# A change to a kernel

A Trainium2 kernel in raw Bass. Each change is traced through the code before it is run; then its result is given, and at the end why.

## The inputs

From the reference program:

~~~python
D_MODEL = 1024
BATCH = 1
SEQ = 256
DEPTH = 1
D_MIX = 2 * D_MODEL
ATTN_WIDTH = D_MIX // 2
SB_HEAD_DIM = 64
SB_HEADS = ATTN_WIDTH // SB_HEAD_DIM
SB_BLOCK = 128
SSD_WIDTH = D_MIX - ATTN_WIDTH
SSD_HEAD_DIM = 64
SSD_HEADS = SSD_WIDTH // SSD_HEAD_DIM
SSD_GROUPS = 2
SSD_STATE = 128
SSD_CONV_K = 4
SSD_CHUNK = 128
SSD_CONV_CH = SSD_WIDTH + 2 * SSD_GROUPS * SSD_STATE
IN_SPLITS = (ATTN_WIDTH, ATTN_WIDTH, ATTN_WIDTH, SSD_WIDTH, SSD_WIDTH,
             SSD_GROUPS * SSD_STATE, SSD_GROUPS * SSD_STATE, SSD_HEADS)
D_IN = sum(IN_SPLITS)
MEM_LEN = 256
XA_HEADS = 4
XA_HEAD_DIM = D_MODEL // XA_HEADS
D_FF = 2816
EPS = 1e-6
D_CONV = 512
CONV_GROUPS = 8
CONV_WIDTH = 3
HG_HEADS = 4
HG_KD = 128
HG_VD = 128
D_HG = HG_HEADS * HG_KD
D_MIX_2 = D_CONV + D_HG
D_IN_2 = 3 * D_CONV + 4 * D_HG
CHUNK = 32
PEER_HEADS = 8
N_KEYS = 128
N_EXPERTS = N_KEYS * N_KEYS
D_QUERY = 256
HALF_Q = D_QUERY // 2
PEER_TOPK = 16
TOKEN_BLOCK = 128
_drawn_inputs = setup_inputs
def setup_inputs(seed=0):
    out = dict(first_inputs(seed))
    for name, value in second_inputs(seed + 1).items():
        if name != "x":
            out[name + "_2"] = value
    return out
def setup_inputs(seed=0):
    import zlib
    import numpy as np
    out = dict(_drawn_inputs(seed))
    spreads = {}
    factors = {'ffn1_post_g': 3.427,
     'conv_b': 2.771,
     'ssd_norm_g': 3.692,
     'attn_norm_g': 3.743,
     'mix_post_g': 2.876,
     'xa_pre_g': 3.299,
     'xa_post_g': 3.294,
     'ffn2_pre_g': 11.729,
     'ffn2_post_g': 20.773,
     'norm_mix_2': 3.147,
     'conv_gain_2': 45.72,
     'hg_lb_logits_2': 8.0,
     'hg_gain_2': 22.562,
     'norm_ffn_2': 31.027,
     'norm_f_2': 7.709}
    for name, (base, spread) in spreads.items():
        noise = np.random.default_rng([zlib.crc32(name.encode()), seed]).standard_normal(out[name].shape)
        drawn = base * np.exp(spread * noise) if base else spread * noise
        out[name] = __import__('jax').numpy.asarray(drawn.astype(out[name].dtype))
    for name, factor in factors.items():
        out[name] = (out[name] * factor).astype(out[name].dtype)
    return out
~~~

## The kernel

This version passes the check below. Parts that the changes do not touch are left out, as marked.

~~~python
from contextlib import ExitStack
import numpy as np
import concourse.bass as bass
from concourse import mybir
F32 = mybir.dt.float32
F32R = mybir.dt.float32r
U32 = mybir.dt.uint32
BF16 = mybir.dt.bfloat16
ACT = mybir.ActivationFunctionType
ALU = mybir.AluOpType
AX_X = mybir.AxisListType.X
P = 128
SEQ = 256
TT = SEQ // P
D = 1024
KT = D // P
# ... lines 17 to 19 left out
EPS = 1e-6
BLK = 1024
SLOTS = 4
PB = 4
# ... lines 24 to 29 left out
BASE, N_BLOCKS = {}, 0
for _name, _n in STREAM:
    BASE[_name] = N_BLOCKS
    N_BLOCKS += _n
EVAC, N_EVAC = {}, 0
for _name, _n in (("kv0", 1), ("w_in", 11), ("kv1", 1), ("kv2", 1), ("kv3", 1), ("xa_q", 2), ("w_in_2", 7), ("peer_q", 4)):
    EVAC[_name] = N_EVAC
    N_EVAC += _n
POST_AT = [BASE["kv0"], BASE["kv3"], BASE["ffn2_up"], BASE["w_in_2"], N_BLOCKS]
GAIN_COL = {"mem": 0, "ffn1": 8, "mix": 16, "xa": 24, "ffn2": 32, "mix2": 40, "peer": 48,
            "attn": 56, "ssd": 64}
CONV_GAIN2, HG_GAIN, CONV_B, CONV_W, CONV_W2, LB = 72, 76, 77, 89, 137, 149
N_COLS = 157
# ... lines 43 to 49 left out
HG_CHUNK = 32
TAIL = 4
EPS_COL = 60
class Chain:
    def __init__(self, engine, semaphore):
        self.engine, self.semaphore, self.count = engine, semaphore, 0
        self.dyn, self.scale = None, 1
# ... lines 57 to 61 left out
        self.dyn, self.scale, self.began = dyn, each, self.count
    def leave(self, times):
        assert self.count - self.began == self.scale
        self.count, self.dyn, self.scale = self.began + times * self.scale, None, 1
def at(static, dyn=None, scale=1):
    return static if dyn is None else dyn * scale + static
def build(nc, stream, w_dt, cols, small_row, rows, x, mem, keys, out):
    ctx = ExitStack()
    B0 = 16512
    def sb(name, shape, kb, dt=F32):
        return nc.alloc_sbuf_tensor_at(name, shape, dt, offset=B0 + int(kb * KB))
    def sem(name):
        return ctx.enter_context(nc.semaphore(name))
    PS = ctx.enter_context(nc.psum_tensor("ps", [P, 4096], F32))
    PAIR = [PS[:, 0:1024], PS[:, 1024:2048]]
    ACC = PS[:, 2048:4096].rearrange("p (t n) -> p t n", t=TT)
    XT_PS = PS[:, 0:2048].rearrange("p (k t) -> p k t", k=KT)
# ... lines 79 to 82 left out
    XTH = sb("xT_high", [P, KT, SEQ], 48, F32R)
    XTL = sb("xT_low", [P, KT, SEQ], 56, F32R)
    KV_PAIR = [PAIR[1], PAIR[1], PAIR[0], PS[:, 2048:3072]]
    IDENT = sb("ident", [P, P], 64)
# ... lines 87 to 90 left out
    COLS = sb("cols", [P, N_COLS], 93)
    STAT = sb("stat", [P, 64], 93.75)
    XAK = sb("xa_kT", [P, 8, SEQ], 97)
    XAV = sb("xa_v", [P, 2, TT, 512], 105)
    HTH = sb("hT_high", [P, FFN_KT, SEQ], 113, F32R)
    HTL = sb("hT_low", [P, FFN_KT, SEQ], 135, F32R)
# ... lines 97 to 104 left out
    BEFORE = sb("before", [P, P], 95.5)
    CAP = sb("cap", [P, P], 96)
    SMALL = sb("small_row_sb", [P, 48], 96.5)
    R = sb("projections", [P, 11, 1024], 113)
# ... lines 109 to 124 left out
    F2, Q2, CG, HC, BG = (r2(n) for n in (0, 1, 4, 5, 6))
    G2, V2 = (R[:, n, :].rearrange("p (t n) -> p t n", t=TT) for n in (2, 3))
    U = sb("conv_u", [P, 4, SEQ], 141)
    Y = sb("conv_y", [P, 4, SEQ], 145)
    MS = sb("conv_ms", [P, 4, SEQ], 149)
    FG = sb("forget", [P, 4, SEQ], 153)
    KH = sb("hg_k", [P, 4, SEQ], 157)
    GC = sb("log_decay", [P, 4, SEQ], 161)
    EG = sb("exp_decay", [P, 4, SEQ], 165)
    KD = sb("k_dec", [P, 4, SEQ], 169)
    QD = sb("q_dec", [P, 4, SEQ], 173)
    KEN = sb("k_end", [P, 4, SEQ], 177)
# ... lines 137 to 142 stand in the diff
    LBS = sb("lower_bound", [P, 8, 4], 204)
    QP = R[:, 0:4, :].rearrange("p a (b t) -> p (a b) t", t=SEQ)
# ... lines 145 to 169 left out
    WDT = sb("w_dt_sb", [P, KT * 16], 201)
    WDTH = sb("w_dt_high", [P, KT * 16], 201.5, F32R)
# ... lines 172 to 177 stand in the diff
    LM = sb("decay", [P, 16, P], 101)
    XD = sb("xs_dt", [P, TT, D], 193)
# ... lines 180 to 188 left out
    def mixer_dst(n, dyn):
# ... lines 190 to 204 left out
    ident_zero, ident_ok = sem("ident_zero"), sem("ident_ok")
    act_chain, dve_chain = sem("act_chain"), sem("dve_chain")
    eps_ok, rms_ok, xn_ok = sem("eps_ok"), sem("rms_ok"), sem("xn_ok")
    xt_ps, xt_high, xt_low = sem("xT_psum"), sem("xT_high_done"), sem("xT_low_done")
    evac_a, evac_d = sem("evac_act"), sem("evac_dve")
# ... lines 210 to 225 left out
    hg_one, hg_ok = sem("hg_masks_one"), sem("hg_masks_ok")
    xs_sc, xs_max, xs_exp, xs_norm = sem("xa_scores"), sem("xa_max"), sem("xa_exp"), sem("xa_norm")
# ... lines 228 to 234 stand in the diff
        sem("key_scores_psum"), sem("key_scores_copied"), sem("hot_one"), sem("hot_ok"), sem("hot_used"))
    gd_ok, gexp_ok, route_ok, rt_ps, rt_ok = (sem("gate_diff"), sem("gate_exp"), sem("route_ok"), sem("routeT_psum"),
                                              sem("routeT_ok"))
    one1_ok, key1_ok, key2_ok, g_ps = sem("one_at_key1_ok"), sem("gate_at_key1_ok"), sem("one_at_key2_ok"), sem("gates_psum")
# ... lines 239 to 244 stand in the diff
    def _(sp):
        sp.dma_start(H[:, 0, :], x[0:P, :]).then_inc(x_in, 16)
        sp.dma_start(H[:, 1, :], x[P:SEQ, :]).then_inc(x1_in, 16)
        sp.dma_start(RING[:, 0, :], stream[0]).then_inc(loaded[0], 16)
        sp.dma_start(COLS[:], cols).then_inc(const_in, 16)
# ... lines 250 to 261 left out
        for tt in range(TT):
# ... lines 263 to 266 left out
    def _(pool):
        pool.memset(IDENT[:], 0.0).then_inc(ident_zero, 1)
        pool.wait_ge(ident_zero, 1)
        pool.affine_select(out=IDENT[:], in_=IDENT[:], compare_op=ALU.not_equal, fill=1.0, base=0,
                           pattern=[[-1, P]], channel_multiplier=1).then_inc(ident_ok, 1)
        pool.dma_start(ROWG[:], rows[0].partition_broadcast(P)).then_inc(row_in, 16)
        for mask in (UPTO, FROM, BEFORE, CAP, ONES):
            pool.memset(mask[:], 1.0).then_inc(masks_one, 1)
        pool.memset(FUTURE[:], 0.0).then_inc(masks_one, 1)
# ... lines 276 to 287 left out
        def ssd():
            pool.wait_ge(dt_d, 3)
            pool.wait_ge(conv_done, 12)
            def adt(tt):
                pool.tensor_tensor(AU[:], SS[:, 12, tt * 16:tt * 16 + 16].unsqueeze(2).to_broadcast([P, 16, P]),
                                   UPTO[:].unsqueeze(1).to_broadcast([P, 16, P]), ALU.mult).then_inc(au_ok, 1)
# ... lines 294 to 310 left out
        pool.memset(CHUNK_ON[:], 1.0).then_inc(hg_one, 1)
        pool.memset(ABD[:], 0.0).then_inc(hg_one, 1)
        pool.memset(GROUP64[:], 1.0 / 64).then_inc(hg_one, 1)
        pool.tensor_copy(IN_CHUNK[:], UPTO[:]).then_inc(hg_one, 1)
        pool.wait_ge(hg_one, 4)
        pool.memset(CHUNK_ON[:].rearrange("p (n c) -> p n c", c=HG_CHUNK)[:, :, 0:1], 0.0).then_inc(hg_ok, 1)
        pool.affine_select(out=IN_CHUNK[:], in_=IN_CHUNK[:], compare_op=ALU.is_ge, fill=0.0, base=0,
                           pattern=[[-HG_CHUNK, 4], [0, HG_CHUNK]], channel_multiplier=1).then_inc(hg_ok, 1)
        pool.affine_select(out=GROUP64[:], in_=GROUP64[:], compare_op=ALU.is_ge, fill=0.0, base=0,
                           pattern=[[-64, 2], [0, 64]], channel_multiplier=1).then_inc(hg_ok, 1)
# ... lines 321 to 326 stand in the diff
                  allow_small_or_imprecise_dtypes=True).then_inc(iota_ok, 1)
        pool.wait_ge(iota_ok, 1)
        pool.wait_ge(xn_ok, 18)
        pool.memset(GE[:, 105:, :], 1.0).then_inc(slots_one, 1)
        for tt in range(TT):
# ... lines 332 to 334 left out
            for p in range(2):
                pool.wait_ge(hot_one, 2 * tt + p + 1)
                hot = HOT[:, p, :, :].rearrange("p (h k) j -> p h k j", h=8)
                pool.tensor_tensor(hot, hot, TOP_ATF[:, tt, p:16:2, :].unsqueeze(2).to_broadcast([P, 8, 16, 16]),
# ... lines 339 to 348 left out
        product(2, late=False)
# ... lines 350 to 353 left out
        pool.dma_start(LAST_GAIN[:], rows[4].partition_broadcast(P)).then_inc(row_in, 16)
    @block.scalar
    def _(act):
        chain = Chain(act, act_chain)
        def split(n0, count, dyn=None):
            for n in range(n0, n0 + count):
                act.wait_ge(loaded[n % SLOTS], at(16 * (n // SLOTS + 1), dyn, 16 // SLOTS))
                if dyn is not None or n >= SLOTS:
                    act.wait_ge(w_used, at(n - SLOTS + 1, dyn))
                act.activation(WH[:, n % SLOTS, :], RING[:, n % SLOTS, :], ACT.Copy).then_inc(w_high, 1)
# ... lines 364 to 371 left out
        def pre_square(k, src, tt, groups=1):
            w, n = D // groups, tt * groups
            for g in range(groups):
                chain(act.activation(XN[:, tt, g * w:g * w + w], src[:, tt, g * w:g * w + w], ACT.Square,
                                     accum_out=STAT[:, n + g:n + g + 1]))
            act.activation(STAT[:, 4 + n:4 + n + groups], STAT[:, n:n + groups], ACT.Sqrt, scale=1.0 / w,
                           bias=STAT[:, EPS_COL:EPS_COL + 1]).then_inc(rms_ok, 1)
# ... lines 379 to 381 left out
        def highs(k, gain, tt, high=XTH):
            for kt in range(KT):
                if kt % 4 == 0:
                    act.wait_ge(xt_ps, 4 * k + 2 * tt + kt // 4 + 1)
                act.activation(high[:, kt, tt * P:(tt + 1) * P], xt_psum(k, tt)[:, kt, :], ACT.Copy,
                               scale=COLS[:, GAIN_COL[gain] + kt:GAIN_COL[gain] + kt + 1]).then_inc(xt_high, 1)
        def evac(stage, dst, n, pair, dyn=None):
            act.wait_ge(w_used, at(BASE[stage] + PB * (n + 1), dyn, PB))
            act.activation(dst(n, dyn)[:, 0:512], pair[:, 0:512], ACT.Copy).then_inc(evac_a, 1)
# ... lines 391 to 420 left out
        def post_square(k, tt, scratch=XN, acc=ACC, eps=STAT[:, EPS_COL:EPS_COL + 1]):
# ... lines 422 to 426 left out
            act.activation(STAT[:, 18 + tt:19 + tt], STAT[:, 16 + tt:17 + tt], ACT.Sqrt, scale=1.0 / D,
                           bias=eps).then_inc(prms_ok, 1)
        def plain(stage, panels, dst, after=()):
            b = BASE[stage]
            for n in range(panels):
                split(b + PB * (n + 1), PB)
                evac(stage, dst, n, PAIR[n % 2])
                if n < len(after):
                    after[n]()
# ... lines 436 to 497 left out
        def step(n, count=1):
# ... lines 499 to 501 left out
        def decay(tt, half):
# ... lines 503 to 505 left out
            for h in range(8 * half, 8 * half + 8):
                last = act.activation(LM[:, h, :], PS[:, 2048 + h * P:2048 + (h + 1) * P], ACT.Exp,
                                      bias=SS[:, 13, tt * 16 + h:tt * 16 + h + 1])
# ... lines 509 to 598 left out
        for tt in range(TT):
            act.wait_ge(xs_max, tt + 1)
            for h in range(4):
                n = tt * 4 + h
                last = act.activation(PE_[:, tt, h, :], ACC[:, tt, h * SEQ:(h + 1) * SEQ], ACT.Exp, scale=1.0 / 16,
                                      bias=STAT[:, 32 + n:33 + n], accum_out=STAT[:, 40 + n:41 + n])
            last.then_inc(xs_exp, 1)
        act.wait_ge(xp_ps, 1)
        act.activation(PT[:, 0:4, :], XT_PS[:, 0:4, :], ACT.Copy).then_inc(xp_sb, 1)
        for bank in range(4):
            act.wait_ge(xo_ps, bank + 1)
            act.activation(HTH[:, 2 * bank:2 * bank + 2, :],
                           PS[:, 2048 + bank * 512:2560 + bank * 512].rearrange("p (k t) -> p k t", k=2),
                           ACT.Copy).then_inc(xo_high, 1)
# ... lines 613 to 625 left out
        act.preload_act_table_set("sqrt_and_others")
        b = BASE["ffn2_down"] + PB
# ... lines 628 to 634 left out
        split(b + 20, 1)
# ... lines 636 to 688 stand in the diff
        highs(8, "peer", 1)
        split(b + 7, 1)
        plain("peer_q", 4, mixer_dst)
        for tt in range(TT):
            act.wait_ge(ks_ps, tt + 1)
            act.activation(SC[:, tt, :, :].rearrange("p a n -> p (a n)"), PS[:, 2048:4096], ACT.Copy).then_inc(ks_sb, 1)
        act.wait_ge(injected, 1)
        b, m = BASE["peer_u"], BASE["peer_v"]
# ... lines 697 to 713 left out
        for tt in range(TT):
            act.wait_ge(gd_ok, tt + 1)
            act.activation(gate_of(tt), gate_of(tt), ACT.Exp).then_inc(gexp_ok, 1)
# ... lines 717 to 719 left out
        for tt in range(TT):
# ... lines 721 to 755 left out
        for tt in range(TT):
            post_square(4, tt, MEM, eps=LAST_EPS[:])
    @block.vector
    def _(dve):
        chain = Chain(dve, dve_chain)
        def split(n0, count, dyn=None):
            for n in range(n0, n0 + count):
                dve.wait_ge(w_high, at(n + 1, dyn))
                dve.tensor_tensor(WL[:, n % SLOTS, :], RING[:, n % SLOTS, :],
                                  WH[:, n % SLOTS, :].bitcast(F32), ALU.subtract).then_inc(w_split, 1)
# ... lines 766 to 776 left out
        def scaled(k, src, tt, groups=1):
# ... lines 778 to 784 left out
        def lows(k, gain, tt, high=XTH, low=XTL):
# ... lines 786 to 792 left out
        def evac(stage, dst, n, pair, dyn=None):
            dve.wait_ge(w_used, at(BASE[stage] + PB * (n + 1), dyn, PB))
            dve.tensor_copy(dst(n, dyn)[:, 512:1024], pair[:, 512:1024]).then_inc(evac_d, 1)
# ... lines 796 to 828 left out
        def post_add(k, tt, factor, acc=ACC):
# ... lines 830 to 838 left out
        def plain(stage, panels, dst, after=()):
            b = BASE[stage]
            for n in range(panels):
                split(b + PB * (n + 1), PB)
                evac(stage, dst, n, PAIR[n % 2])
                if n < len(after):
                    after[n]()
# ... lines 846 to 915 left out
        def step(n, count=1):
# ... lines 917 to 955 left out
        dve.wait_ge(evac_a, EVAC["w_in"] + 2)
        dve.wait_ge(evac_d, EVAC["w_in"] + 2)
# ... lines 958 to 961 left out
        dve.wait_ge(evac_a, EVAC["w_in"] + 3)
        dve.wait_ge(evac_d, EVAC["w_in"] + 3)
# ... lines 964 to 971 left out
        dve.tensor_scalar(SS[:, 6, :], SS[:, 3, :], -1.0, 1e-30, ALU.add, ALU.add).then_inc(dt_d, 1)
# ... lines 973 to 978 left out
        chain(dve.scalar_tensor_tensor(SS[:, 10, :], SS[:, 0, :], 0.0, SS[:, 9, :], ALU.max, ALU.add))
# ... lines 980 to 985 left out
        dve.tensor_tensor(SS[:, 14, 0:16], PS[:, 3168:3184], SS[:, 13, 0:16], ALU.add).then_inc(acs_ok, 1)
        step(14)
        conv(2, 3)
        step(15)
# ... lines 990 to 995 stand in the diff
                          UPTO[:].unsqueeze(1).to_broadcast([P, 4, P]), ALU.mult).then_inc(cb_ok, 1)
# ... lines 997 to 1011 left out
        dve.tensor_tensor(YS[:, 0, :], YS[:, 0, :], PS[:, 2048:3072], ALU.add).then_inc(y_used, 1)
# ... lines 1013 to 1027 left out
        dve.tensor_tensor(YS[:, 1, :], YS[:, 1, :], XDD[:], ALU.add).then_inc(y_used, 1)
        step(32, 3)
        panel(8)
        for tt in range(TT):
# ... lines 1032 to 1068 left out
        for tt in range(TT):
# ... lines 1070 to 1073 left out
        for tt in range(TT):
# ... lines 1075 to 1077 left out
            dve.tensor_tensor(PE_[:, tt, :, :], PE_[:, tt, :, :],
                              STAT[:, 48:56][:, s].unsqueeze(2).to_broadcast([P, 4, SEQ]), ALU.mult).then_inc(xs_norm, 1)
        dve.wait_ge(xp_ps, 2)
        dve.tensor_copy(PT[:, 4:8, :], XT_PS[:, 4:8, :]).then_inc(xp_sb, 1)
        for bank in range(4):
            dve.wait_ge(xo_high, bank + 1)
            k2 = slice(2 * bank, 2 * bank + 2)
            dve.tensor_tensor(HTL[:, k2, :], PS[:, 2048 + bank * 512:2560 + bank * 512].rearrange("p (k t) -> p k t", k=2),
                              HTH[:, k2, :].bitcast(F32), ALU.subtract).then_inc(xo_low, 1)
# ... lines 1087 to 1109 left out
        lb = COLS[:, LB:LB + 8].rearrange("p (r f) -> p r f", r=2)
        chain(dve.tensor_tensor(LBS[:, 4, :], lb[:, 0, :], lb[:, 1, :], ALU.max))
        dve.tensor_tensor(LBS[:, 0:2, :], lb, LBS[:, 4, :].unsqueeze(1).to_broadcast([P, 2, 4]),
# ... lines 1113 to 1198 stand in the diff
        add_product(0)
        split(b + 4, 1)
        updated_scale(8, 0, 8)
        dve.wait_ge(w_used, BASE["peer_q"])
# ... lines 1203 to 1236 left out
        for tt in range(TT):
# ... lines 1238 to 1263 left out
        for tt in range(TT):
# ... lines 1265 to 1334 left out
        for tt in range(TT):
# ... lines 1336 to 1339 left out
    def _(pe):
# ... lines 1341 to 1344 left out
        def turn_tile(k, tt):
            pe.wait_ge(xn_ok, 2 * k + tt + 1)
            for kt in range(KT):
                last = pe.transpose(xt_psum(k, tt)[:, kt, :], XN[:, tt, kt * P:(kt + 1) * P], IDENT[:])
                if kt % 4 == 3:
                    last.then_inc(xt_ps, 1)
# ... lines 1351 to 1353 left out
        def panel_tokens(n0, pair, dyn=None, blocks=range(PB), high=XTH, low=XTL):
# ... lines 1355 to 1364 left out
        def panel_features(n0, pair, dyn=None, blocks=range(PB), high=XTH, low=XTL, norm=None):
            for b in blocks:
                s = (n0 + b) % SLOTS
                pe.wait_ge(w_split, at(n0 + b + 1, dyn))
                turned(norm, 1, 2 * b + 2)
                for kt in (2 * b, 2 * b + 1):
                    for ft in range(4):
                        w = slice((kt % 2) * 512 + ft * P, (kt % 2) * 512 + (ft + 1) * P)
                        last = product(pair[:, ft * SEQ:(ft + 1) * SEQ], WH[:, s, w], WL[:, s, w],
                                       high[:, kt, :], low[:, kt, :], kt == 0 and ft % 2 == 0, kt == KT - 1)
                last.then_inc(w_used, 1)
        def plain(stage, kinds, norm):
            for n, kind in enumerate(kinds):
                if n >= 2:
                    pe.wait_ge(evac_a, EVAC[stage] + n - 1)
                    pe.wait_ge(evac_d, EVAC[stage] + n - 1)
                if n:
                    (panel_tokens if kind == "t" else panel_features)(BASE[stage] + PB * n, PAIR[n % 2])
                else:
                    panel_features(BASE[stage], PAIR[0], norm=norm)
# ... lines 1385 to 1436 left out
        def rows_product(stage, kts, part, high=HTH, low=HTL, acc=ACC, norm=None):
            for kt in part:
                pe.wait_ge(w_split, BASE[stage] + kt + 1)
                turned(norm, 1, kt % KT + 1)
                row_block(stage, kt, 0, high, low, acc, kts)
                row_block(stage, kt, 1, high, low, acc, kts).then_inc(w_used, 1)
# ... lines 1443 to 1450 left out
        def kv_panel(n, blocks=range(PB)):
# ... lines 1452 to 1501 left out
        def mix(n, blocks=range(PB)):
            if n == 1:
                kv_out(0)
            if n >= 2 and 0 in blocks:
                pe.wait_ge(evac_a, EVAC["w_in"] + n - 1)
                pe.wait_ge(evac_d, EVAC["w_in"] + n - 1)
            if n:
                (panel_tokens if n >= 7 else panel_features)(BASE["w_in"] + PB * n, PAIR[n % 2], None, blocks)
            else:
# ... lines 1511 to 1522 stand in the diff
                last = pe.transpose(PS[:, 2048 + ft * P:2048 + (ft + 1) * P], CV[:, ft, tt * P:(tt + 1) * P], IDENT[:])
            last.then_inc(xs_ps, 1)
# ... lines 1525 to 1539 left out
        for tt in range(TT):
# ... lines 1541 to 1556 left out
        for tt in range(TT):
# ... lines 1558 to 1637 left out
        pe.wait_ge(evac_a, EVAC["xa_q"] + 2)
        pe.wait_ge(evac_d, EVAC["xa_q"] + 2)
        for tt in range(TT):
# ... lines 1641 to 1645 left out
        for half in range(2):
# ... lines 1647 to 1654 left out
        for ft in range(8):
            for mt in range(2):
                last = pe.matmul(PS[:, 2048 + ft * SEQ:2048 + (ft + 1) * SEQ],
                                 XAV[:, ft // 4, mt, ft % 4 * P:ft % 4 * P + P], PT[:, ft // 2 * 2 + mt, :],
                                 start=mt == 0, stop=mt == 1)
            if ft % 2:
                last.then_inc(xo_ps, 1)
        pe.wait_ge(xo_low, 4)
        rows_product("xa_o", 8, range(4))
        rows_tail("xa_o", 8)
        turn_tile(6, 0)
        ffn_up("ffn2_up", 1, 6, 1)
        rows_product("ffn2_down", FFN_KT, range(FFN_KT - TAIL))
# ... lines 1668 to 1686 stand in the diff
                for h in range(4):
                    last = pe.matmul(PS[:, 2048 + j * 512 + h * P:2048 + j * 512 + (h + 1) * P], KE[rows, tt, h, :],
# ... lines 1689 to 1732 stand in the diff
        pe.wait_ge(keys_in, 16)
        pe.wait_ge(evac_a, EVAC["peer_q"] + 4)
        pe.wait_ge(evac_d, EVAC["peer_q"] + 4)
        b, m = BASE["peer_u"], BASE["peer_v"]
# ... lines 1737 to 1746 left out
        for tt in range(TT):
# ... lines 1748 to 1755 left out
        for tt in range(TT):
# ... lines 1757 to 1767 left out
        for tt in range(TT):
# ... lines 1769 to 1794 left out
        def v_half(v, tt, end=False):
# ... lines 1796 to 1826 left out
def panels(w):
    n = w.shape[1] // 512
    return w.reshape(PB, 2, P, n, 512).transpose(3, 0, 2, 1, 4).reshape(n * PB, P, BLK)
def row_blocks(w):
    return w.reshape(-1, P, BLK)
# ... lines 1832 to 1835 left out
def kernel(**inputs):
    import concourse.bacc as bacc
    from concourse.bass_utils import run_bass_kernel_spmd
    a = {k: np.ascontiguousarray(v) for k, v in inputs.items()}
# ... lines 1840 to 1842 left out
    kv = panels(g["xa_wkv"])
    parts = [
        panels(gate_up(g["ffn1_w_gu"])), row_blocks(g["ffn1_w_down"]), kv[:PB],
        panels(np.concatenate([g["w_in"][:, 4096:5632], g["w_in"][:, :2048], g["w_in"][:, 3072:4096],
                               g["w_in"][:, 2048:3072]], axis=1)), kv[PB:3 * PB],
# ... lines 1848 to 1854 stand in the diff
        [col(g[k]) for k in ("mem_g", "ffn1_pre_g", "mix_pre_g", "xa_pre_g", "ffn2_pre_g", "norm_mix_2",
                             "norm_ffn_2", "attn_norm_g", "ssd_norm_g", "conv_gain_2", "hg_gain_2", "conv_b")]
        + [g["conv_w"].reshape(4, 12, P).transpose(2, 1, 0).reshape(P, 48),
           g["conv_w_2"].reshape(3, 4, P).transpose(2, 1, 0).reshape(P, 12),
           g["hg_lb_logits_2"].reshape(2, 4, P).transpose(2, 0, 1).reshape(P, 8)], axis=1)
    arrays = {
        "stream": np.concatenate(parts, axis=0),
        "w_dt": g["w_in"][:, 5632:].reshape(KT, P, 16).transpose(1, 0, 2).reshape(P, KT * 16),
        "cols": cols,
        "small_row": np.concatenate([g["dt_bias"], g["a_log"], g["d_skip"]]).reshape(1, 48),
        "rows": np.stack([g["ffn1_post_g"], g["mix_post_g"], g["xa_post_g"], g["ffn2_post_g"], g["norm_f_2"]]),
# ... lines 1866 to 1875 left out
~~~

## The check

Each version is built for the chip and then run in the instruction-level simulator with its race detector on. The run must end, and the outputs must be finite and agree with the reference within bounds. A version can fail by a data race, a semaphore race, a deadlock, NaN or inf, wrong values, a read of memory that it has not written, or a refusal by the build. The simulator fills memory that was never written with NaN and refuses most reads of bytes that still belong to an earlier tile.

## Change 1, to the kernel above

~~~diff
--- before.py
+++ after.py
@@ -137,6 +137,11 @@
     KE = sb("k_end_tokens", [P, TT, 4, P], 181)
     ABD = sb("hg_scores", [P, TT, 4, P], 185)
     ST2 = sb("hg_states", [P, 7, 4, P], 189)
+    HO = sb("hg_out", [P, TT, 4, P], 169)
+    HSQ = sb("hg_square", [P, 4, P], 177)
+    HOH = sb("hg_outT_high", [P, 4, SEQ], 113, F32R)
+    HOL = sb("hg_outT_low", [P, 4, SEQ], 153, F32R)
+    HOT_PS = PS[:, 2560:3584].rearrange("p (h t) -> p h t", h=4)
     GROUP64 = sb("group64", [P, P], 203)
     IN_CHUNK = sb("in_chunk", [P, P], 203.5)
     CHUNK_ON = sb("chunk_on", [P, 4 * SEQ], 85)
@@ -172,6 +177,8 @@
     WDTL = sb("w_dt_low", [P, KT * 16], 202, F32R)
     SS = sb("ssd_small", [P, 16, 32], 202.5)
     FUTURE = sb("future", [P, P], 204.5)
+    FUTURE_R = sb("future_r", [P, P], 205, F32R)
+    IDENT_R = sb("ident_r", [P, P], 64.5, F32R)
     CV = sb("conv_out", [P, 12, SEQ], 157)
     XSN = sb("xs_tokens", [P, TT, D], 169)
     AU = sb("adt_upto", [P, 16, P], 113)
@@ -228,7 +235,7 @@
     xp_ps, xp_sb, xo_ps, xo_high, xo_low = (sem("xa_probsT_psum"), sem("xa_probsT_ok"), sem("xa_o_psum"),
                                             sem("xa_o_high"), sem("xa_o_low"))
     c2_d, c2_a, c2_p = sem("conv2_dve"), sem("conv2_act"), sem("conv2_pe")
-    hg_d, hg_a, hg_p = sem("hg_dve"), sem("hg_act"), sem("hg_pe")
+    hg_d, hg_a, hg_p, u_ok = sem("hg_dve"), sem("hg_act"), sem("hg_pe"), sem("conv_u_ok")
     kv_ps, s_ok = sem("kv_psum"), sem("states_ok")
     keys_in, iota_ok, injected = sem("keys_in"), sem("iota_ok"), sem("residual_in_psum")
     ks_ps, ks_sb, hot_one, hot_ok, hot_used = (
@@ -239,6 +246,7 @@
     tops_ok, gelu_ok, weighed, prod_ok = sem("tops_ok"), sem("gelu_done"), sem("group_weighed"), sem("block_weighed")
     slots_one, wt_high, wt_low = sem("slots_one"), sem("weighted_high"), sem("weighted_low")
     final_ok = sem("final_ok")
+    future_r = sem("future_r_ok")
     yz_ok, z_silu, y_done = sem("yz_ok"), sem("z_silu"), sem("y_done")
     block = ctx.enter_context(nc.Block())
     @block.sync
@@ -321,6 +329,9 @@
         pool.wait_ge(hg_ok, 3)
         pool.affine_select(out=GROUP64[:], in_=GROUP64[:], compare_op=ALU.is_ge, fill=0.0, base=63,
                            pattern=[[64, 2], [0, 64]], channel_multiplier=-1).then_inc(hg_ok, 1)
+        pool.wait_ge(evac_a, EVAC["w_in_2"] + 6)
+        pool.wait_ge(evac_d, EVAC["w_in_2"] + 6)
+        pool.tensor_tensor(U[:], CG, HC, ALU.mult).then_inc(u_ok, 1)
         pool.wait_ge(h_done, 10)
         pool.dma_start(KEYS[:], keys).then_inc(keys_in, 16)
         pool.iota(IOTA[:], pattern=[[1, P]], base=0, channel_multiplier=0,
@@ -636,53 +647,90 @@
         highs(7, "mix2", 1)
         split(b + 21, 1)
         e = EVAC["w_in_2"]
-        def after_f():
-            act.wait_ge(hg_d, 1)
-            act.activation(LBS[:, 2:4, :], LBS[:, 0:2, :], ACT.Exp).then_inc(hg_a, 1)
-            act.wait_ge(evac_a, e + 1)
-            act.wait_ge(evac_d, e + 1)
-            act.activation(FG[:], F2, ACT.Sigmoid).then_inc(hg_a, 1)
-        def after_q():
-            act.wait_ge(evac_a, e + 2)
-            act.wait_ge(evac_d, e + 2)
-            act.activation(Q2, Q2, ACT.Silu)
-        def after_g():
-            act.wait_ge(evac_a, e + 3)
-            act.wait_ge(evac_d, e + 3)
-            act.activation(G2, G2, ACT.Silu).then_inc(hg_a, 1)
-            act.preload_act_table_set("natural_log_exp_and_others")
-            act.wait_ge(hg_d, 2)
-            act.activation(GC[:], FG[:], ACT.Ln).then_inc(hg_a, 1)
-        def after_v():
-            act.wait_ge(hg_d, 3)
-            act.activation(EG[:], GC[:], ACT.Exp).then_inc(hg_a, 1)
-            act.activation(KD[:], GC[:], ACT.Exp, scale=-1.0).then_inc(hg_a, 1)
-        def after_c():
-            act.wait_ge(hg_d, 4)
-            act.activation(KEN[:], KEN[:], ACT.Exp).then_inc(hg_a, 1)
-        plain("w_in_2", 7, mixer_dst, (after_f, after_q, after_g, after_v, after_c))
+        def late_step(n, count=1):
+            split(BASE["w_in_2"] + PB + n, count)
+        def late_panel(n):
+            evac("w_in_2", mixer_dst, n, PAIR[n % 2])
+        def late_out(n):
+            act.wait_ge(evac_a, e + n + 1)
+            act.wait_ge(evac_d, e + n + 1)
+        def head_scale(tt):
+            act.wait_ge(hg_p, 3 + tt)
+            o = PS[:, 3584:4096] if tt == 0 else PS[:, 2048:2560]
+            r, m, q = (STAT[:, c + 4 * tt:c + 4 * tt + 4] for c in (32, 40, 48))
+            for h in range(4):
+                last = act.activation(HSQ[:, h, :], o[:, h * P:(h + 1) * P], ACT.Square, accum_out=r[:, h:h + 1])
+            chain(last)
+            chain(act.activation(m, r, ACT.Ln, scale=1.0 / P, bias=STAT[:, EPS_COL:EPS_COL + 1]))
+            act.activation(q, m, ACT.Exp, scale=-0.5).then_inc(hg_a, 1)
+        late_step(0, 2)
+        act.wait_ge(hg_d, 1)
+        act.activation(LBS[:, 2:4, :], LBS[:, 0:2, :], ACT.Exp).then_inc(hg_a, 1)
+        late_step(2, 2)
+        late_panel(0)
+        late_out(0)
+        act.activation(FG[:], F2, ACT.Sigmoid).then_inc(hg_a, 1)
+        act.preload_act_table_set("natural_log_exp_and_others")
+        late_step(4, 2)
+        act.wait_ge(hg_d, 2)
+        act.activation(GC[:], FG[:], ACT.Ln).then_inc(hg_a, 1)
+        late_step(6, 2)
+        late_panel(1)
+        late_step(8)
+        act.wait_ge(hg_d, 4)
+        act.activation(KEN[:], KEN[:], ACT.Exp).then_inc(hg_a, 1)
+        act.activation(KD[:], GC[:], ACT.Exp, scale=-1.0).then_inc(hg_a, 1)
+        late_step(9)
+        act.activation(EG[:], GC[:], ACT.Exp).then_inc(hg_a, 1)
+        late_step(10, 2)
+        late_panel(2)
+        late_out(1)
+        act.activation(Q2, Q2, ACT.Silu).then_inc(hg_a, 1)
+        late_out(2)
+        act.activation(G2, G2, ACT.Silu).then_inc(hg_a, 1)
+        act.preload_act_table_set("natural_log_exp_and_others")
+        late_step(12, 3)
         act.wait_ge(hg_p, 1)
-        act.activation(KE[:].rearrange("p t h n -> p (t h n)"), PS[:, 0:1024], ACT.Copy).then_inc(hg_a, 1)
-        act.wait_ge(c2_d, 1)
-        act.activation(MS[:], Y[:], ACT.Square).then_inc(c2_a, 1)
+        act.activation(KE[:].rearrange("p t h n -> p (t h n)"), PS[:, 2048:3072], ACT.Copy).then_inc(hg_a, 1)
+        late_step(15)
+        late_panel(3)
+        late_step(16, 2)
         act.wait_ge(kv_ps, 1)
         act.activation(ST2[:, 0, :, :].rearrange("p h n -> p (h n)"), PS[:, 2048:2560], ACT.Copy).then_inc(s_ok, 1)
-        act.wait_ge(c2_d, 2)
-        act.activation(MS[:], MS[:], ACT.Sqrt).then_inc(c2_a, 1)
-        act.wait_ge(c2_d, 3)
-        act.activation(XTH[:, 0:4, :], Y[:], ACT.Copy).then_inc(c2_a, 1)
-        act.wait_ge(hg_p, 4)
-        for n in range(8):
-            last = act.activation(U[:, n // 2, n % 2 * P:n % 2 * P + P], PS[:, n * P:(n + 1) * P], ACT.Square, accum_out=STAT[:, 32 + n:33 + n])
-        last.then_inc(hg_a, 1)
-        act.wait_ge(hg_d, 8)
-        act.activation(STAT[:, 48:56], STAT[:, 40:48], ACT.Sqrt).then_inc(hg_a, 1)
-        act.wait_ge(hg_p, 5)
-        act.activation(XTH[:, 4:8, :], XT_PS[:, 4:8, :], ACT.Copy, scale=COLS[:, HG_GAIN:HG_GAIN + 1]).then_inc(hg_a, 1)
+        late_step(18, 2)
+        late_panel(4)
+        late_step(20, 2)
+        head_scale(0)
+        late_step(22, 2)
+        late_panel(5)
+        late_step(24)
+        head_scale(1)
+        late_step(25, 2)
+        act.wait_ge(hg_p, 6)
+        act.activation(HOH[:], HOT_PS, ACT.Copy, scale=COLS[:, HG_GAIN:HG_GAIN + 1]).then_inc(hg_a, 1)
+        late_step(27)
+        late_panel(6)
+        def halves(t, half):
+            return t[:, 2 * half:2 * half + 2, :]
+        b = BASE["w_out_2"] + PB
+        for half in range(2):
+            act.wait_ge(c2_d, half + 1)
+            act.activation(halves(MS, half), halves(Y, half), ACT.Square).then_inc(c2_a, 1)
+        split(b, 1)
+        for half in range(2):
+            act.wait_ge(c2_p, half + 1)
+            m = halves(MS, half).rearrange("p f t -> p (f t)")
+            chain(act.activation(m, PS[:, 1024 + half * 512:1536 + half * 512], ACT.Ln,
+                                 bias=STAT[:, EPS_COL:EPS_COL + 1]))
+            act.activation(m, m, ACT.Exp, scale=-0.5).then_inc(c2_a, 1)
+        for half in range(2):
+            act.wait_ge(c2_d, half + 3)
+            act.activation(halves(XTH[:, 4:8, :], half), halves(Y, half), ACT.Copy).then_inc(c2_a, 1)
+            split(b + 1 + half, 1)
         act.preload_act_table_set("sqrt_and_others")
-        b = BASE["w_out_2"] + PB
-        split(b, 6)
+        split(b + 3, 1)
         updated_square(8, 0, 8)
+        split(b + 4, 2)
         updated_square(8, 1, 8)
         highs(8, "peer", 0)
         split(b + 6, 1)
@@ -990,6 +1038,9 @@
         panel(3)
         step(16, 2)
         dve.wait_ge(masks_ok, 5)
+        dve.wait_ge(ident_ok, 1)
+        dve.tensor_copy(FUTURE_R[:], FUTURE[:]).then_inc(future_r, 1)
+        dve.tensor_copy(IDENT_R[:], IDENT[:]).then_inc(future_r, 1)
         dve.wait_ge(cb_ps, 1)
         dve.tensor_copy(BN[:], PS[:, 3200:3456].rearrange("p (g n) -> p g n", g=2)).then_inc(cb_ok, 1)
         dve.tensor_tensor(CBM[:].rearrange("p t g n -> p (t g) n"), PS[:, 3584:4096].rearrange("p (a n) -> p a n", a=4),
@@ -1113,86 +1164,118 @@
                           ALU.subtract).then_inc(hg_d, 1)
         def chunks(t):
             return t[:].rearrange("p h (n c) -> p (h n) c", c=HG_CHUNK)
-        def after_f():
-            dve.wait_ge(hg_a, 1)
-            chain(dve.tensor_tensor(LBS[:, 4, :], LBS[:, 2, :], LBS[:, 3, :], ALU.add))
-            chain(dve.reciprocal(LBS[:, 5, :], LBS[:, 4, :]))
-            chain(dve.tensor_tensor(LBS[:, 6, :], LBS[:, 2, :], LBS[:, 5, :], ALU.mult))
-            chain(dve.tensor_scalar(LBS[:, 7, :], LBS[:, 6, :], -1.0, 1.0, ALU.mult, ALU.add))
-            dve.wait_ge(hg_a, 2)
-            for ft in range(4):
-                last = dve.tensor_scalar(FG[:, ft, :], FG[:, ft, :], LBS[:, 7, ft:ft + 1], LBS[:, 6, ft:ft + 1],
-                                         ALU.mult, ALU.add)
-            last.then_inc(hg_d, 1)
-            dve.wait_ge(hg_d, 2)
-            chain(dve.tensor_scalar(KH[:], FG[:], -1.0, 1.0, ALU.mult, ALU.add))
-        def after_g():
-            dve.wait_ge(hg_a, 4)
-            dve.wait_ge(hg_ok, 4)
-            flat = GC[:].rearrange("p h t -> p (h t)")
-            dve.tensor_tensor_scan(flat, CHUNK_ON[:], flat, 0.0, ALU.mult, ALU.add).then_inc(hg_d, 1)
-            dve.wait_ge(hg_d, 3)
-            dve.tensor_tensor(chunks(KEN), chunks(GC)[:, :, HG_CHUNK - 1:].to_broadcast([P, 32, HG_CHUNK]), chunks(GC),
-                              ALU.subtract).then_inc(hg_d, 1)
-        def after_v():
-            dve.wait_ge(hg_a, 6)
-            dve.scalar_tensor_tensor(QD[:], Q2, P ** -0.5, EG[:], ALU.mult, ALU.mult)
-            dve.tensor_tensor(KD[:], KD[:], KH[:], ALU.mult).then_inc(hg_d, 1)
-        def after_c():
-            dve.wait_ge(hg_a, 7)
-            dve.tensor_tensor(KEN[:], KEN[:], KH[:], ALU.mult).then_inc(hg_d, 1)
-        plain("w_in_2", 7, mixer_dst, (after_f, lambda: None, after_g, after_v, after_c))
-        dve.wait_ge(evac_a, EVAC["w_in_2"] + 7)
-        dve.wait_ge(evac_d, EVAC["w_in_2"] + 7)
-        chain(dve.tensor_tensor(U[:], CG, HC, ALU.mult))
-        for ft in range(4):
+        def late_step(n, count=1):
+            split(BASE["w_in_2"] + PB + n, count)
+        def late_panel(n):
+            evac("w_in_2", mixer_dst, n, PAIR[n % 2])
+        def states(n0, n1):
+            for n in range(n0, n1):
+                dve.wait_ge(s_ok, n)
+                for h in range(4):
+                    last = dve.scalar_tensor_tensor(
+                        ST2[:, n, h, :], ST2[:, n - 1, h, :], EG[:, h, (n + 1) * HG_CHUNK - 1:(n + 1) * HG_CHUNK],
+                        PS[:, 2048 + n % 4 * 512 + h * P:2048 + n % 4 * 512 + (h + 1) * P], ALU.mult, ALU.add)
+                last.then_inc(s_ok, 1)
+        def head_out(tt):
+            dve.wait_ge(hg_a, 10 + tt)
+            o = PS[:, 3584:4096] if tt == 0 else PS[:, 2048:2560]
+            chain(dve.tensor_tensor(HO[:, tt, :, :], o.rearrange("p (h n) -> p h n", h=4),
+                                    STAT[:, 48 + tt * 4:52 + tt * 4].unsqueeze(2).to_broadcast([P, 4, P]), ALU.mult))
+            dve.tensor_tensor(HO[:, tt, :, :], HO[:, tt, :, :], G2[:, tt, :].rearrange("p (h n) -> p h n", h=4),
+                              ALU.mult).then_inc(hg_d, 1)
+        def conv2(ft):
             w = [COLS[:, CONV_W2 + 3 * ft + j:CONV_W2 + 3 * ft + j + 1] for j in range(3)]
             chain(dve.tensor_scalar(Y[:, ft, :], U[:, ft, :], w[2], None, ALU.mult))
             for back in (1, 2):
                 chain(dve.scalar_tensor_tensor(Y[:, ft, back:], U[:, ft, :SEQ - back], w[2 - back], Y[:, ft, back:],
                                                ALU.mult, ALU.add))
-        dve.tensor_tensor(Y[:], Y[:], BG, ALU.mult).then_inc(c2_d, 1)
+        late_step(0, 2)
+        dve.wait_ge(hg_a, 1)
+        chain(dve.tensor_tensor(LBS[:, 4, :], LBS[:, 2, :], LBS[:, 3, :], ALU.add))
+        chain(dve.reciprocal(LBS[:, 5, :], LBS[:, 4, :]))
+        chain(dve.tensor_tensor(LBS[:, 6, :], LBS[:, 2, :], LBS[:, 5, :], ALU.mult))
+        chain(dve.tensor_scalar(LBS[:, 7, :], LBS[:, 6, :], -1.0, 1.0, ALU.mult, ALU.add))
+        late_step(2, 2)
+        late_panel(0)
+        dve.wait_ge(hg_a, 2)
+        for ft in range(4):
+            last = dve.tensor_scalar(FG[:, ft, :], FG[:, ft, :], LBS[:, 7, ft:ft + 1], LBS[:, 6, ft:ft + 1],
+                                     ALU.mult, ALU.add)
+        last.then_inc(hg_d, 1)
+        dve.wait_ge(hg_d, 2)
+        chain(dve.tensor_scalar(KH[:], FG[:], -1.0, 1.0, ALU.mult, ALU.add))
+        late_step(4, 2)
+        dve.wait_ge(hg_a, 3)
+        dve.wait_ge(hg_ok, 4)
+        flat = GC[:].rearrange("p h t -> p (h t)")
+        dve.tensor_tensor_scan(flat, CHUNK_ON[:], flat, 0.0, ALU.mult, ALU.add).then_inc(hg_d, 1)
+        dve.wait_ge(hg_d, 3)
+        dve.tensor_tensor(chunks(KEN), chunks(GC)[:, :, HG_CHUNK - 1:].to_broadcast([P, 32, HG_CHUNK]), chunks(GC),
+                          ALU.subtract).then_inc(hg_d, 1)
+        late_step(6, 2)
+        late_panel(1)
+        late_step(8)
+        dve.wait_ge(hg_a, 4)
+        dve.tensor_tensor(KEN[:], KEN[:], KH[:], ALU.mult).then_inc(hg_d, 1)
+        dve.wait_ge(hg_a, 5)
+        dve.tensor_tensor(KD[:], KD[:], KH[:], ALU.mult).then_inc(hg_d, 1)
+        late_step(9, 3)
+        late_panel(2)
+        dve.wait_ge(hg_a, 7)
+        dve.scalar_tensor_tensor(QD[:], Q2, P ** -0.5, EG[:], ALU.mult, ALU.mult).then_inc(hg_d, 1)
+        late_step(12, 4)
+        late_panel(3)
+        late_step(16)
         dve.wait_ge(hg_p, 2)
         for tt in range(TT):
             last = dve.copy_predicated(ABD[:, tt, :, :], IN_CHUNK[:].bitcast(U32).unsqueeze(1).to_broadcast([P, 4, P]),
-                                       PS[:, 1024 + tt * 512:1536 + tt * 512].rearrange("p (h n) -> p h n", h=4))
+                                       PS[:, 3072 + tt * 512:3584 + tt * 512].rearrange("p (h n) -> p h n", h=4))
         last.then_inc(hg_d, 1)
-        dve.wait_ge(s_ok, 1)
-        for n in range(1, 7):
-            if n == 4:
-                dve.wait_ge(c2_p, 1)
-                chain(dve.tensor_scalar(MS[:].rearrange("p f t -> p (f t)"), PS[:, 1024:2048], EPS, None, ALU.add))
-                dve.reciprocal(MS[:], MS[:]).then_inc(c2_d, 1)
-                dve.wait_ge(kv_ps, 2)
-            if n > 1:
-                dve.wait_ge(s_ok, n)
-            for h in range(4):
-                last = dve.scalar_tensor_tensor(
-                    ST2[:, n, h, :], ST2[:, n - 1, h, :], EG[:, h, (n + 1) * HG_CHUNK - 1:(n + 1) * HG_CHUNK],
-                    PS[:, 2048 + n % 4 * 512 + h * P:2048 + n % 4 * 512 + (h + 1) * P], ALU.mult, ALU.add)
-            last.then_inc(s_ok, 1)
-        dve.wait_ge(c2_a, 2)
-        for ft in range(4):
-            last = dve.scalar_tensor_tensor(Y[:, ft, :], Y[:, ft, :], COLS[:, CONV_GAIN2 + ft:CONV_GAIN2 + ft + 1],
-                                            MS[:, ft, :], ALU.mult, ALU.mult)
-        last.then_inc(c2_d, 1)
-        dve.wait_ge(c2_a, 3)
-        dve.tensor_tensor(XTL[:, 0:4, :], Y[:], XTH[:, 0:4, :].bitcast(F32), ALU.subtract).then_inc(c2_d, 1)
-        dve.wait_ge(hg_a, 9)
-        chain(dve.tensor_scalar(STAT[:, 40:48], STAT[:, 32:40], 1.0 / P, EPS, ALU.mult, ALU.add))
-        dve.reciprocal(STAT[:, 40:48], STAT[:, 40:48]).then_inc(hg_d, 1)
-        dve.wait_ge(hg_a, 10)
-        for tt in range(TT):
-            o = U[:, 2 * tt:2 * tt + 2, :].rearrange("p a t -> p (a t)").rearrange("p (h n) -> p h n", h=4)
-            chain(dve.tensor_tensor(o, PS[:, tt * 512:tt * 512 + 512].rearrange("p (h n) -> p h n", h=4),
-                                    STAT[:, 48 + tt * 4:52 + tt * 4].unsqueeze(2).to_broadcast([P, 4, P]), ALU.mult))
-            last = dve.tensor_tensor(o, o, G2[:, tt, :].rearrange("p (h n) -> p h n", h=4), ALU.mult)
-        last.then_inc(hg_d, 1)
-        dve.wait_ge(hg_a, 11)
-        dve.scalar_tensor_tensor(XTL[:, 4:8, :], XT_PS[:, 4:8, :], COLS[:, HG_GAIN:HG_GAIN + 1],
-                                 XTH[:, 4:8, :].bitcast(F32), ALU.mult, ALU.subtract).then_inc(hg_d, 1)
+        late_step(17)
+        states(1, 4)
+        late_step(18, 2)
+        late_panel(4)
+        late_step(20, 2)
+        dve.wait_ge(kv_ps, 2)
+        states(4, 7)
+        late_step(22)
+        head_out(0)
+        late_step(23)
+        late_panel(5)
+        late_step(24)
+        dve.wait_ge(u_ok, 1)
+        conv2(0)
+        late_step(25)
+        head_out(1)
+        conv2(1)
+        late_step(26)
+        conv2(2)
+        dve.wait_ge(hg_a, 12)
+        dve.scalar_tensor_tensor(HOL[:], HOT_PS, COLS[:, HG_GAIN:HG_GAIN + 1], HOH[:].bitcast(F32),
+                                 ALU.mult, ALU.subtract).then_inc(hg_d, 1)
+        late_step(27)
+        conv2(3)
+        late_panel(6)
+        def halves(t, half):
+            return t[:, 2 * half:2 * half + 2, :]
         b = BASE["w_out_2"] + PB
-        split(b, 4)
+        dve.wait_ge(evac_a, EVAC["w_in_2"] + 7)
+        dve.wait_ge(evac_d, EVAC["w_in_2"] + 7)
+        for half in range(2):
+            dve.tensor_tensor(halves(Y, half), halves(Y, half), halves(BG, half), ALU.mult).then_inc(c2_d, 1)
+        split(b, 1)
+        for half in range(2):
+            dve.wait_ge(c2_a, half + 3)
+            for ft in (2 * half, 2 * half + 1):
+                last = dve.scalar_tensor_tensor(Y[:, ft, :], Y[:, ft, :], COLS[:, CONV_GAIN2 + ft:CONV_GAIN2 + ft + 1],
+                                                MS[:, ft, :], ALU.mult, ALU.mult)
+            last.then_inc(c2_d, 1)
+        for half in range(2):
+            dve.wait_ge(c2_a, half + 5)
+            dve.tensor_tensor(halves(XTL[:, 4:8, :], half), halves(Y, half), halves(XTH[:, 4:8, :], half).bitcast(F32),
+                              ALU.subtract).then_inc(c2_d, 1)
+            split(b + 1 + half, 1)
+        split(b + 3, 1)
         def add_product(tt):
             dve.tensor_tensor(H[:, tt, :], H[:, tt, :], ACC[:, tt, :], ALU.add).then_inc(h_done, 1)
         dve.wait_ge(acc0_done, 5)
@@ -1511,12 +1594,13 @@
                 panel_features(BASE["w_in"], PAIR[0], norm=2)
         def row_sums(tt, half):
             pe.wait_ge(au_ok, tt + 1)
+            pe.wait_ge(future_r, 2)
             for q in (2 * half, 2 * half + 1):
                 o = PS[:, 2048 + q * 512:2560 + q * 512]
                 pe.matmul(o, ONES[:], AU[:, 4 * q:4 * q + 4, :].rearrange("p h n -> p (h n)"),
                           start=True, stop=False)
-                last = pe.matmul(o.rearrange("p (h n) -> p h n", h=4), IDENT[:],
-                                 FUTURE[:].unsqueeze(1).to_broadcast([P, 4, P]), start=False, stop=True)
+                last = pe.matmul(o.rearrange("p (h n) -> p h n", h=4), IDENT_R[:],
+                                 FUTURE_R[:].unsqueeze(1).to_broadcast([P, 4, P]), start=False, stop=True)
             last.then_inc(row_ps, 1)
         def xs_tokens(tt):
             for ft in range(8):
@@ -1668,19 +1752,28 @@
         rows_tail("ffn2_down", FFN_KT)
         turn_tile(7, 0)
         turn_tile(7, 1)
-        plain("w_in_2", "ffttfff", 7)
-        pe.wait_ge(evac_a, EVAC["w_in_2"] + 7)
-        pe.wait_ge(evac_d, EVAC["w_in_2"] + 7)
-        pe.wait_ge(hg_d, 6)
-        for tt in range(TT):
-            for h in range(4):
-                last = pe.transpose(PS[:, (tt * 4 + h) * P:(tt * 4 + h + 1) * P], KEN[:, h, tt * P:(tt + 1) * P], IDENT[:])
-        last.then_inc(hg_p, 1)
-        for tt in range(TT):
-            for h in range(4):
-                o, t = 1024 + (tt * 4 + h) * P, slice(tt * P, (tt + 1) * P)
-                last = pe.matmul(PS[:, o:o + P], KD[:, h, t], QD[:, h, t], start=True, stop=True)
-        last.then_inc(hg_p, 1)
+        def late(n, blocks=range(PB)):
+            if n >= 2 and 0 in blocks:
+                pe.wait_ge(evac_a, EVAC["w_in_2"] + n - 1)
+                pe.wait_ge(evac_d, EVAC["w_in_2"] + n - 1)
+            if n:
+                (panel_tokens if n in (2, 3) else panel_features)(BASE["w_in_2"] + PB * n, PAIR[n % 2], None, blocks)
+            else:
+                panel_features(BASE["w_in_2"], PAIR[0], norm=7)
+        def keys_to_tokens():
+            pe.wait_ge(hg_d, 5)
+            for tt in range(TT):
+                for h in range(4):
+                    o = 2048 + (tt * 4 + h) * P
+                    last = pe.transpose(PS[:, o:o + P], KEN[:, h, tt * P:(tt + 1) * P], IDENT[:])
+            last.then_inc(hg_p, 1)
+        def chunk_scores():
+            pe.wait_ge(hg_d, 7)
+            for tt in range(TT):
+                for h in range(4):
+                    o, t = 3072 + (tt * 4 + h) * P, slice(tt * P, (tt + 1) * P)
+                    last = pe.matmul(PS[:, o:o + P], KD[:, h, t], QD[:, h, t], start=True, stop=True)
+            last.then_inc(hg_p, 1)
         def chunk_kv(tt):
             for j in range(4 - tt):
                 rows = slice(HG_CHUNK * j, HG_CHUNK * (j + 1))
@@ -1689,44 +1782,60 @@
                                      V2[rows, tt, h * P:(h + 1) * P], start=True, stop=True,
                                      tile_position=(HG_CHUNK * j, 0))
             last.then_inc(kv_ps, 1)
-        pe.wait_ge(hg_a, 8)
+        def head_products(tt):
+            base = 2048 if tt else 3584
+            for h in range(4):
+                o = base + h * P
+                pe.matmul(PS[:, o:o + P], ABD[:, tt, h, :], V2[:, tt, h * P:(h + 1) * P],
+                          start=h == 0, stop=False, skip_group_check=True)
+            for n in range(max(1, 4 * tt), 4 * tt + 4):
+                rows = slice(HG_CHUNK * (n % 4), HG_CHUNK * (n % 4 + 1))
+                for h in range(4):
+                    o = base + h * P
+                    last = pe.matmul(PS[rows, o:o + P], QD[:, h, n * HG_CHUNK:(n + 1) * HG_CHUNK],
+                                     ST2[:, n - 1, h, :], start=False, stop=True, skip_group_check=True)
+            last.then_inc(hg_p, 1)
+        def turn_heads(tt):
+            pe.wait_ge(hg_d, 9 + tt)
+            for h in range(4):
+                last = pe.transpose(HOT_PS[:, h, tt * P:(tt + 1) * P], HO[:, tt, h, :], IDENT[:])
+            last.then_inc(hg_p, 1)
+        for n in range(3):
+            late(n)
+        late(3, range(0, 3))
+        keys_to_tokens()
+        chunk_scores()
+        late(3, range(3, 4))
+        late(4, range(0, 2))
+        pe.wait_ge(evac_a, EVAC["w_in_2"] + 4)
+        pe.wait_ge(evac_d, EVAC["w_in_2"] + 4)
+        pe.wait_ge(hg_a, 9)
+        pe.wait_ge(hg_d, 8)
         chunk_kv(0)
-        pe.wait_ge(c2_a, 1)
-        pe.wait_ge(hg_d, 7)
-        for half in range(2):
-            last = pe.matmul(PS[:, 1024 + half * 512:1536 + half * 512], GROUP64[:],
-                             MS[:, 2 * half:2 * half + 2, :].rearrange("p f t -> p (f t)"), start=True, stop=True)
-        last.then_inc(c2_p, 1)
+        late(4, range(2, 4))
+        late(5, range(0, 1))
         pe.wait_ge(s_ok, 4)
         chunk_kv(1)
-        for tt in range(TT):
-            for h in range(4):
-                o = tt * 512 + h * P
-                last = pe.matmul(PS[:, o:o + P], ABD[:, tt, h, :], V2[:, tt, h * P:(h + 1) * P],
-                                 start=h == 0, stop=False, skip_group_check=True)
-            if tt == 0:
-                last.then_inc(hg_p, 1)
-            else:
-                pe.wait_ge(s_ok, 7)
-            for n in range(max(1, 4 * tt), 4 * tt + 4):
-                rows = slice(HG_CHUNK * (n % 4), HG_CHUNK * (n % 4 + 1))
-                if n > 1:
-                    pe.wait_ge(s_ok, n)
-                for h in range(4):
-                    o = tt * 512 + h * P
-                    last = pe.matmul(PS[rows, o:o + P], QD[:, h, n * HG_CHUNK:(n + 1) * HG_CHUNK],
-                                     ST2[:, n - 1, h, :], start=False, stop=True, skip_group_check=True)
-        last.then_inc(hg_p, 1)
-        pe.wait_ge(hg_d, 9)
-        for tt in range(TT):
-            o = U[:, 2 * tt:2 * tt + 2, :].rearrange("p a t -> p (a t)")
-            for h in range(4):
-                last = pe.transpose(XT_PS[:, 4 + h, tt * P:(tt + 1) * P], o[:, h * P:(h + 1) * P], IDENT[:])
-        last.then_inc(hg_p, 1)
-        pe.wait_ge(hg_d, 10)
-        pe.wait_ge(c2_d, 4)
-        rows_product("w_out_2", 8, range(4), XTH, XTL)
+        head_products(0)
+        late(5, range(1, 4))
+        pe.wait_ge(s_ok, 7)
+        head_products(1)
+        late(6, range(0, 1))
+        turn_heads(0)
+        late(6, range(1, 3))
+        turn_heads(1)
+        late(6, range(3, 4))
+        pe.wait_ge(hg_d, 11)
+        rows_product("w_out_2", 8, range(0, 1), HOH, HOL)
+        for half in range(2):
+            pe.wait_ge(c2_a, half + 1)
+            pe.matmul(PS[:, 1024 + half * 512:1536 + half * 512], GROUP64[:],
+                      MS[:, 2 * half:2 * half + 2, :].rearrange("p f t -> p (f t)"), start=True, stop=True
+                      ).then_inc(c2_p, 1)
+        rows_product("w_out_2", 8, range(1, 4), HOH, HOL)
+        pe.wait_ge(c2_d, 6)
         rows_tail("w_out_2", 8, XTH, XTL)
+        turn_tile(8, 0)
         turn_tile(8, 0)
         turn_tile(8, 1)
         plain("peer_q", "ffff", 8)
@@ -1848,7 +1957,7 @@
         row_blocks(np.concatenate([g["w_out"][1024:], g["w_out"][:1024]], axis=0)), kv[3 * PB:], panels(g["xa_wq"]), row_blocks(g["xa_wo"]),
         panels(gate_up(g["ffn2_w_gu"])), row_blocks(g["ffn2_w_down"]),
         panels(g["w_in_2"].reshape(D, 7, 512)[:, [4, 3, 6, 5, 0, 1, 2]].reshape(D, 3584)),
-        row_blocks(g["w_out_2"]), panels(g["peer_wq_2"]),
+        row_blocks(np.concatenate([g["w_out_2"][512:], g["w_out_2"][:512]], axis=0)), panels(g["peer_wq_2"]),
         u, v,
     ]
     cols = np.concatenate(
~~~

### Trace

1. The hunks in order.
 - Buffers: `HO` at 169 KB, `HSQ` at 177, `HOH` at 113, `HOL` at 153, and `HOT_PS` on PSUM columns 2560 to 3583.
 - Buffers: `FUTURE_R` at 205 and `IDENT_R` at 64.5, both F32R.
 - Semaphores: `u_ok` and `future_r`.
 - Pool: computes `U` after six `w_in_2` evacuations.
 - Scalar: the `w_in_2` work is interleaved with weight splits, with renumbered `hg_a` and `c2_a`.
 - Vector: copies into `FUTURE_R` and `IDENT_R`; the same interleaving with `hg_d`, `s_ok` and `c2_d`.
 - PE: `row_sums` uses the F32R copies; `late`, `keys_to_tokens`, `head_products` and `turn_heads` replace the serial section; one more `turn_tile(8, 0)`.
 - Host: the row halves of `w_out_2` are swapped.

2. Are the new F32R operands written before use? Vector writes both, each with `.then_inc(future_r, 1)`, after `masks_ok` 5 and `ident_ok` 1, and PE has `pe.wait_ge(future_r, 2)`. `FUTURE_R` is 512 bytes per partition and ends at 205.5 KB: 16512 + 210432 = 226944 bytes, below 229376. `IDENT` ends at 64.5, where `IDENT_R` begins; its other neighbour is in left-out lines.

3. Do the `hg_a` numbers match? Scalar increments: `LBS` 1, `FG` 2, `GC` 3, `KEN` 4, `KD` 5, `EG` 6, `Q2` 7, `G2` 8, `KE` 9, `head_scale` 10 and 11, `HOH` 12. Vector waits 4 before the `KEN` product, 5 before `KD`, 7 before `QD`, 10 + tt in `head_out` and 12 before `HOL`. PE waits 9 before `chunk_kv(0)`. Each meets its producer.

4. Do `hg_d` and `hg_p` match? `hg_d`: lower bounds 1, `FG` 2, scan 3, difference 4, `KEN` 5, `KD` 6, `QD` 7, `ABD` 8, `HO` 9 and 10, `HOL` 11. PE waits 5 for keys, 7 for scores, 8 for `chunk_kv(0)`, 9 + tt for `turn_heads` and 11 for `w_out_2`. `hg_p` runs keys 1, scores 2, heads 3 and 4, turns 5 and 6; the waits are 1, 2, 3 + tt and 6. These agree.

5. Is PSUM reuse ordered? Keys take columns 2048 to 3071 and scores 3072 to 4095. `chunk_kv(0)` overwrites banks 4 to 7 after `hg_a` 9 and `hg_d` 8, which are the copies out. `chunk_kv(1)` follows `s_ok` 4, so products 1 to 3 have been read, bank 7 included. `head_products(0)` then uses bank 7. `head_products(1)` in bank 4 and the turns in banks 5 and 6 follow `s_ok` 7. The `w_out_2` products follow `hg_d` 11, after `HOT_PS` was read by both engines.

6. Are the aliases safe? `HO` lies over `KD`; `head_out(0)` follows `hg_a` 10, hence `hg_p` 3, issued after the score matmuls that read `KD`, and matmuls complete in program order by the Trainium skill's TensorE page. `HSQ` lies over `KEN`, whose transposes come before `hg_p` 1. `HOH` lies over `F2`, consumed by the sigmoid, whose `hg_a` 2 Vector waits for before it raises the `hg_d` 2 that Scalar waits for. `HOL` lies over `FG`, read by `GC`'s Ln before `hg_a` 3 and by Vector itself.

7. Is `U` ordered? Pool waits both evacuation counts at +6, which covers panels 4 and 5, namely `CG` and `HC`. Vector waits `u_ok` 1 before `conv2(0)`. No cycle appears: panel 5 is evacuated by both engines before that point.

8. Does the convolution tail agree? `c2_a`: squares 1 and 2, Exp 3 and 4, copies 5 and 6. `c2_d`: products 1 and 2, scaled 3 and 4, lows 5 and 6. PE waits `c2_a` half + 1, Scalar waits `c2_p` half + 1, and PE waits `c2_d` 6 before `rows_tail`. The group matmul in columns 1024 to 2047 needs panel 5 evacuated; `c2_a` 1 follows `c2_d` 1, which follows `evac` +7. The host swap puts the `hg` rows first, and `HOH`/`HOL` are multiplied first. This closes.

9. What does the extra transpose call do? The new PE order is `rows_tail("w_out_2", 8, XTH, XTL)`, `turn_tile(8, 0)`, `turn_tile(8, 0)`, `turn_tile(8, 1)`. Each call waits `xn_ok` and adds one to `xt_ps` at `kt % 4 == 3`, so two per call. Before norm 8, eight norms of two tiles give 8 × 4 = 32, the base in `4 * k + 2 * tt + kt // 4 + 1`.

10. Could `rows_tail` have lost a call that the extra line replaces? The printed `ffn2_down` section has `rows_tail` followed by `turn_tile(7, 0)` and `turn_tile(7, 1)`, and `rows_tail` is not altered. The old code for norm 8 also had one call per tile. Three calls therefore give 33, 34; 35, 36; 37, 38.

11. What do the readers do? `highs(8, "peer", 0)` waits 33 for kt 0 and 34 for kt 4, then reads `xt_psum(8, 0)[:, kt, :]`. The second `turn_tile(8, 0)` repeats `pe.wait_ge(xn_ok, 17)`, already met, and rewrites the same columns at once. Nothing makes PE wait for Scalar's reads. So at `xt_ps` 33, Scalar's read and PE's second write of the same bytes are unordered.

12. Does anything close that? The body of `turn_tile` is printed whole: one wait on `xn_ok`, the transposes and the increment. The later `plain("peer_q", ...)` waits come after all three calls. Nothing closes it.

13. What follows for tile 1? `highs(8, "peer", 1)` waits 35 and 36, which the duplicate call supplies, so it may read `xt_psum(8, 1)` before or while `turn_tile(8, 1)` writes it. That is a second unordered pair. By the Trainium skill's PSUM page, a TensorE write and a ScalarE read of one bank and quadrant at the same time also collide.

14. Weighing: the pipelined section closes on its counts. The repeated `turn_tile(8, 0)` leaves PE writes unordered with Scalar's reads of the same PSUM bytes on every schedule, and wrong values would only follow from it. Every wait is still met, the counts being too high rather than too low, so a hang is not expected. The forecast is a data race reported at the norm 8 transposes.

Verdict before the run: it fails with a data race (chance of passing: 3 in 100).

### Result

The version failed with a data race.

~~~text
PsumBankConflict: PSUM bank conflict (core 0): Activation READ(ps) and the earlier PE WRITE(ps) both use PSUM bank 4, partitions 0-31, and nothing orders them: the earlier instruction is PE instruction #4490 and engine Activation is only synchronized with PE instructions through #4482.
Prior Instruction I-8656 :  PE Matmult out=[dt.float32@ps_set+2432:[[4096, 128], [1, 128]]] in=[dt.float32@ident_54_set:[[128, 128], [1, 128]], dt.float32@xn_56_set+384:[[2048, 128], [1, 128]]] start_tensor_calc=True stop_tensor_calc=True is_transpose=True tile_size=(128, 128) tile_position=(0, 0)  update:S[xT_psum]++1
Current Instruction I-1724 : ACT Activation wait:S[xT_psum]>=33 out=[dt.float32r@xT_high_52_set:[[2048, 128], [1, 128]]] in=[dt.float32@ps_set+2048:[[4096, 128], [1, 128]], 0, dt.float32@cols_59_set+48:[[157, 128], [1, 1]], 0] func=ActivationFunctionType.Copy  update:S[xT_high_done]++1
~~~

## Trying a fix

Step 11 found it. PE #4490 writes column 2432, which is kt 3 of the repeated `turn_tile(8, 0)`, eight transposes after #4482. Activation's wait for `xT_psum` 33 covers PE instructions only through #4482, while its read starts at column 2048 of the same bank 4.

~~~diff
--- before.py
+++ after.py
@@ -1837,5 +1837,4 @@
         rows_tail("w_out_2", 8, XTH, XTL)
         turn_tile(8, 0)
-        turn_tile(8, 0)
         turn_tile(8, 1)
         plain("peer_q", "ffff", 8)
~~~

With one call per tile, norm 8 raises `xt_ps` to 33 and 34 for tile 0 and 35 and 36 for tile 1, as `highs` counts them. No later write reaches tile 0's columns before its readers finish. No buffer or other count moves. The remaining risk is a second fault in the interleaved section or in the unprinted neighbours of `IDENT_R` and `FUTURE_R`; the printed counts close, so a pass is likely. Chance of passing: 93 in 100.

The patched version passed the check.

The run confirms that one call per tile is enough for the check; the patched version was not run on a chip. The try's sentence that no later write reaches tile 0's columns before its readers finish rests partly on left-out lines, Vector's reads among them; the passing run bears it out in the simulator. The patch cures the fault: the second write of tile 0 is gone and no wait was added. It gives up no overlap and no part of the interleaving. The code shows no better place. `IDENT_R`, `FUTURE_R` and the other hunks were tested only together.

## Why change 1 failed

The deciding rule is the message's, unordered use of one bank by two engines; the Trainium skill's PSUM page states it per bank and quadrant. Before the change each tile was written once, and each half tile was read only after its own increment. The surviving call's `kt` 4 to 7 begin at column 2560, in bank 5, beside bank 4's reads.

A chip would be harmed if the accesses overlap: that page reports a collision error and mostly wrong read data for a TensorE write against a ScalarE read. Not run.

The trace in hindsight. The forecast was right. Steps 9 and 11 decided it. Step 13's bank-and-quadrant rule is the one reported; the named pair uses different columns of one bank, while step 11's same-byte pair is equally unordered.

Step 12's "printed whole" rests on left-out lines directly after the printed increment; the message settles that no ordering was there. Step 13's tile 1 pair, with 35 and 36 supplied early, is not named by the message; the patched version lacks it. The patched version keeps the sections of steps 2 to 8, so their doubts close in the simulator.

To carry over. When a change rearranges calls that fill PSUM and raise a counted semaphore, count the calls per tile against the reader's threshold formula. A repeated call both rewrites a bank whose reader is already released and meets the next tile's wait early.
